# Transformer layer with adaptive modulation, gated linear recurrence, forget-gate attention and MLP

A Trainium2 kernel in raw Bass, and a series of changes to it. Each change is traced through the code, then its result is given.

The kernel streams most weights through four `raw` slots; ACT copies each unit into `w_hi`, DVE or Pool forms the remainder `w_lo`, and PE multiplies with both halves into eight PSUM banks grouped as `SET_P` and `SET_Q`. Most of `w_ada` travels in the same stream; DVE accumulates its rows into the two halves of `acc`, `column_job` or `row_job` sums a half into a bank, and DVE takes the result as scales, shifts or gates. Units 0 to 17 feed the recurrence, and eight projection groups of eight units feed the gate branch and the queries, keys and values; attention, the output projection and an MLP in eight chunks follow. Each engine runs its own instruction stream, and hand-placed semaphore waits alone order buffers, slots and banks between them.

## The inputs

The reference program's inputs, by name, type and shape:

~~~text
x: float32 [1, 512, 2048]
c: float32 [1, 2048]
w_ada: float32 [1, 2048, 12288]
b_ada: float32 [1, 12288]
g_pre_mix: float32 [1, 2048]
g_post_mix: float32 [1, 2048]
g_pre_mlp: float32 [1, 2048]
g_post_mlp: float32 [1, 2048]
w_in: float32 [1, 2048, 5128]
conv_w: float32 [1, 4, 1024]
conv_b: float32 [1, 1024]
w_rg: float32 [1, 16, 64, 64]
b_rg: float32 [1, 1024]
w_ig: float32 [1, 16, 64, 64]
b_ig: float32 [1, 1024]
lru_lambda: float32 [1, 1024]
b_forget: float32 [1, 8]
g_lru_out: float32 [1, 1024]
g_att_out: float32 [1, 1024]
w_out: float32 [1, 2048, 2048]
w_ff1: float32 [1, 2048, 8192]
w_ff2: float32 [1, 8192, 2048]
~~~

## The kernel

This version passes the check below. Parts that the changes do not touch are left out, as marked.

~~~python
from contextlib import ExitStack
import concourse.bass as bass
from concourse import mybir
F32 = mybir.dt.float32
F32R = mybir.dt.float32r
ALU = mybir.AluOpType
ACT = mybir.ActivationFunctionType
AX = mybir.AxisListType.X
P = 128
EPS = 1e-6
LRU_C = 8.0
MASKED = -1e30
RING = 4
COLS = 512
LAG = 3
def hybrid_layer(nc, x, c, w_ada, b_ada, g_pre_mix, g_post_mix, g_pre_mlp, g_post_mlp, w_in, conv_w, conv_b,
                 w_rg, b_rg, w_ig, b_ig, lru_lambda, b_forget, g_lru_out, g_att_out, w_out, w_ff1, w_ff2, out):
    S, D = x.shape[1], x.shape[2]
    D_LRU, D_ATT, D_FF = conv_b.shape[1], g_att_out.shape[1], w_ff1.shape[2]
    HEADS = b_forget.shape[1]
    DH = D_ATT // HEADS
    CW = conv_w.shape[1]
    LB = w_rg.shape[2]
    KT = D // P
    NT = S // P
    CT = D_LRU // P
    CHUNKS = 8
    FT = D_FF // CHUNKS // P
    assert (S, D, DH, KT, NT, CT, FT, CW, HEADS, LB) == (512, 2048, 128, 16, 4, 8, 8, 4, 8, 64)
    x2 = x.rearrange("b s d -> (b s) d")
    out2 = out.rearrange("b s d -> (b s) d")
    w_ada2, w_in2, w_out2, w_ff12, w_ff22 = (w.rearrange("l k n -> (l k) n") for w in (w_ada, w_in, w_out, w_ff1, w_ff2))
    U_LAST = 2 * KT // 2
    U_PROJ = U_LAST + 2
    U_ATT = U_PROJ + 8 * 8
    U_OUT = U_ATT + HEADS
    U_MLP = U_OUT + 24
    PER_CHUNK = 32
    U_LOOP = U_MLP + PER_CHUNK
    REST = [(2, 0), (0, 1), (1, 1), (2, 1), (3, 0), (3, 1)]
    def ada_after(n):
        if U_PROJ <= n < U_ATT:
            return 1 + (n >= U_ATT - 8)
        return 2 * (U_OUT + 3 <= n < U_OUT + 15 or U_MLP + 8 <= n < U_MLP + 24)
    stream, main_pos, ada_pos, ada_of = [], {}, {}, {}
    for n in range(U_LOOP):
        main_pos[n] = len(stream)
        stream.append(("w", n))
        ada_of[n] = []
        for _ in range(ada_after(n)):
            a = len(ada_pos)
            ada_of[n].append(a)
            ada_pos[a] = len(stream)
            stream.append(("ada", a))
    POS_LOOP = len(stream)
    assert len(ada_pos) == 16 * 8 and PER_CHUNK % RING == 0
    COLUMNS_AT = {1: 6, 2: 4, 3: 4, 4: 4, 5: 4, 6: 4, 7: 2}
    ADA_COL = [base * D + g * COLS for base in (4, 3, 2, 5) for g in range(4)]
    def place(pos):
        return pos % RING, 16 * (pos // RING + 1)
    def chunk_raw(ck, j):
        if isinstance(ck, int) and ck == 0:
            return place(main_pos[U_MLP + j])
        slot, count = place(POS_LOOP + j)
        return slot, count + (ck - 1) * (16 * PER_CHUNK // RING)
    def unit(n):
        return (*place(main_pos[n]), n % RING)
    def lo_count(n):
        return n // 2 + 1 if n < U_LAST else n - 7
    with ExitStack() as ctx:
        def sb(name, shape, dt=F32):
            return ctx.enter_context(nc.sbuf_tensor(name, shape, dt))
        def sem(name):
            return ctx.enter_context(nc.semaphore(name))
        def overlay(*specs):
            with ExitStack() as phase:
                return [phase.enter_context(nc.sbuf_tensor(n, s, d)) for n, s, d in specs]
# ... lines 78 to 96 left out
        G_PRE_MIX, G_PRE_MLP, CONVW, CONVB, B_RG, B_IG, LAMBDA, G_LRU, G_ATT = 0, 16, 32, 64, 72, 80, 88, 96, 104
# ... lines 98 to 100 left out
        _, h_lo, hs, rg, ig, ut, wrg, wig, a_sq, sq = overlay(
            ("pad2", [P, KT, COLS], F32), ("h_lo", [P, KT, COLS], F32R), ("hs", [P, CT, COLS], F32),
            ("rg", [P, CT, COLS], F32), ("ig", [P, CT, COLS], F32), ("ut", [P, CT, COLS], F32),
            ("wrg", [P, CT, P], F32), ("wig", [P, CT, P], F32), ("a_sq", [P, 2, COLS], F32), ("sq", [P, COLS], F32))
        yl_hi, yl_lo, ya_hi, ya_lo, yacc, qT, kT, vv, LP, PT, nF, nFm = overlay(
            ("yl_hi", [P, CT, COLS], F32R), ("yl_lo", [P, CT, COLS], F32R), ("ya_hi", [P, HEADS, COLS], F32R),
            ("ya_lo", [P, HEADS, COLS], F32R), ("yacc", [P, NT, 2, COLS], F32), ("qT", [P, HEADS, S], F32),
# ... lines 108 to 119 left out
        banks = [ctx.enter_context(nc.psum_tensor(f"bank{b}", [P, COLS], F32)) for b in range(8)]
        SET_P, SET_Q = banks[:4], banks[4:]
        f_scr = nc.dram_tensor("f_scratch", [HEADS, S], F32, kind="Internal").ap()
        x1_scr = nc.dram_tensor("x1_scratch", [S, D], F32, kind="Internal").ap()
# ... lines 124 to 169 left out
        def col(base, i=0, n=1):
            return vcol[:, base + i:base + i + n]
        block = ctx.enter_context(nc.Block())
        SCORE_AT = {3: (banks[4], 0), 2: (banks[5], 0), 0: (banks[5], 3 * P), 1: (banks[6], 0)}
        LP_AT = [0, P, 3 * P, 6 * P]
        PT_PSUM = {0: (banks[4], 0), 1: (banks[5], 0), 3: (banks[5], 3 * P), 2: (banks[6], 0)}
        PT_AT = {0: 0, 1: 4 * P, 3: 7 * P, 2: 8 * P}
        GATE2_AFTER = (12, 18, 21, 26)
        @block.sync
        def _(sp):
            def slot_free(pos):
# ... lines 181 to 187 left out
                else:
                    sp.wait_ge(lo_ready, lo_count(n))
            def rows(w, r0, c0, tall=2, cols=COLS):
                return w[r0:r0 + tall * P, c0:c0 + cols].rearrange("(k p) n -> p k n", p=P)
            def source(n):
# ... lines 193 to 207 left out
            def mlp_source(ck, j):
                if j < 16:
                    g, v = divmod(j, 8)
                    return w_ff12[v * 2 * P:(v + 1) * 2 * P, bass.ds(ck * (FT * P) + g * COLS, COLS)].rearrange("(k p) n -> p k n", p=P)
                g, v = divmod(j - 16, 4)
                return w_ff22[bass.ds(ck * (FT * P) + v * 2 * P, 2 * P), g * COLS:(g + 1) * COLS].rearrange("(k p) n -> p k n", p=P)
            def load_init(m):
                if m:
                    sp.wait_ge(acc_first, m)
                parts = ((D + m * 256, 0, 256), (m * 256, 256, 256)) if m < 8 else ((ADA_COL[m - 8], 0, COLS),)
                for c0, at, width in parts:
                    sp.dma_start(acc_init[0:1, at:at + width], b_ada[0:1, c0:c0 + width]).then_inc(init_in, 16)
            def load(pos):
                slot, _ = place(pos)
# ... lines 222 to 253 left out
            def chunk(ck):
                for j in range(PER_CHUNK):
                    slot, _ = chunk_raw(1, j)
                    sp.wait_ge(lo_ready, ck * PER_CHUNK + (U_MLP + j - RING - 7))
                    sp.dma_start(raw[:, slot].rearrange("p (k n) -> p k n", k=2), mlp_source(ck, j)).then_inc(raw_in[slot], 16)
# ... lines 259 to 266 left out
        def _(pe):
            def unit_ready(n):
                if n < U_LAST and n % 2:
                    pe.wait_ge(lo_pool, n // 2 + 1)
                else:
                    pe.wait_ge(lo_ready, lo_count(n))
            def w_tile(slot, k, width=COLS):
                return (w_hi[:, slot, k * width:(k + 1) * width], w_lo[:, slot, k * width:(k + 1) * width])
            def feature_major(bank_of, w, act_hi, act_lo, kt, n_kt, blocks=range(4)):
                hi, lo = w
                for m in blocks:
                    b, cols = bank_of[m], slice(m * P, (m + 1) * P)
                    pe.matmul(b[:, :], lo[:, cols], act_hi[:, kt, :], start=(kt == 0), stop=False)
                    pe.matmul(b[:, :], hi[:, cols], act_lo[:, kt, :], start=False, stop=False)
                    last = pe.matmul(b[:, :], hi[:, cols], act_hi[:, kt, :], start=False, stop=(kt == n_kt - 1))
                return last
            def token_major(bank_of, w, act_hi, act_lo, kt, n_kt):
                hi, lo = w
                for t in range(NT):
                    b, tok = bank_of[t], slice(t * P, (t + 1) * P)
                    pe.matmul(b[:, :], act_lo[:, kt, tok], hi, start=(kt == 0), stop=False)
                    pe.matmul(b[:, :], act_hi[:, kt, tok], lo, start=False, stop=False)
                    last = pe.matmul(b[:, :], act_hi[:, kt, tok], hi, start=False, stop=(kt == n_kt - 1))
                return last
            def sums_ready(m):
                if m < 8:
                    pe.wait_ge(gst_used, 2 * (m + 1))
                else:
                    pe.wait_ge(ada_used, 8 * (m - 7))
            def column_job(m, bank):
                sums_ready(m)
                for b in range(4):
                    last = pe.matmul(bank[:, b:b + 1], acc[:, m % 2, b * P:(b + 1) * P], ones[:, 0:1], start=True, stop=True)
                last.then_inc(acc_read, 1)
            def row_job(m, bank):
                sums_ready(m)
                pe.matmul(bank[:, :], ones[:, :], acc[:, m % 2, :], start=True, stop=True).then_inc(acc_read, 1)
            def stats_job(bank):
                for t in range(NT):
                    last = pe.matmul(bank[:, t:t + 1], ssq[:, t * P:(t + 1) * P], ones[:, 0:1], start=True, stop=True)
                last.then_inc(row_done, 1)
# ... lines 308 to 318 left out
            for j in range(8):
                pe.wait_ge(mod_read, j) if j else pe.wait_ge(vcol_ready, 1)
                column_job(j, banks[7])
                if j == 0:
                    pe.wait_ge(xt_copied, KT)
                for n, group, blocks in ((2 * j, SET_P, range(4)), (2 * j + 1, SET_Q, range(3))):
# ... lines 325 to 328 left out
                    last.then_inc(unit_used, 1)
            pe.wait_ge(mod_read, 8)
            for n in (U_LAST, U_LAST + 1):
                unit_ready(n)
                for k in range(8):
                    last = feature_major([banks[7]], w_tile(n % RING, k, P), h_hi, h_lo, 8 * (n - U_LAST) + k, KT, range(1))
                last.then_inc(unit_used, 1)
            def gates(ch):
                pe.wait_ge(conv_done, ch + 1)
                if ch < 2:
                    pe.wait_ge(u_copied, 6 + 2 * ch)
                else:
                    pe.wait_ge(sig_done, 2 * (ch - 1))
                b = 4 + 2 * (ch % 2)
                pe.matmul(banks[b][:, :], wrg[:, ch, :], hs[:, ch, :], start=True, stop=True)
                pe.matmul(banks[b + 1][:, :], wig[:, ch, :], hs[:, ch, :], start=True, stop=True).then_inc(z_done, 1)
            GATES_AFTER = {U_PROJ: [0], U_PROJ + 1: [1], U_PROJ + 2: [2], U_PROJ + 3: [3], U_PROJ + 5: [4, 5], U_PROJ + 7: [6, 7]}
            pe.wait_ge(gw_in, 64)
            for gi in range(8):
                bank_of = (SET_P, SET_Q)[gi % 2]
                other = (SET_Q, SET_P)[gi % 2][0]
                if gi >= 2:
                    pe.wait_ge(mod_read, 8 + gi - 1)
                if gi == 0:
                    pe.wait_ge(u_copied, 4)
                elif gi == 1:
                    pe.wait_ge(sig_done, 16)
                elif gi in (2, 3):
                    pe.wait_ge(gelu_done, 4 * (gi - 1))
                elif gi in (4, 5):
                    pe.wait_ge(q_copied, 4 * (gi - 3))
                else:
                    bank_of = (SET_Q, SET_P)[gi % 2]
                    other = (SET_P, SET_Q)[gi % 2][1]
                    if gi == 6:
                        pe.wait_ge(k_copied, 4)
                        pe.wait_ge(wf_lo_ready, 1)
                        for kt in range(KT):
                            last = feature_major([banks[0]], (wf_hi[:, kt, :], wf_lo[:, kt, :]), h_hi, h_lo, kt, KT, range(1))
                        last.then_inc(f_done, 1)
                        pe.wait_ge(k_copied, 8)
                    else:
                        pe.wait_ge(f_read, 1)
                        pe.wait_ge(row_std, 1)
                for v in range(8):
                    n = U_PROJ + 8 * gi + v
                    unit_ready(n)
                    for k in range(2):
                        w = w_tile(n % RING, k)
                        if gi < 6:
                            last = feature_major(bank_of, w, h_hi, h_lo, 2 * v + k, KT)
                        else:
                            last = token_major(bank_of, w, h_hi, h_lo, 2 * v + k, KT)
                    last.then_inc(unit_used, 1)
                    for ch in GATES_AFTER.get(n, []):
                        gates(ch)
                    if gi and v == COLUMNS_AT[gi]:
                        for s, count in {1: [(gelu_done, 4)], 2: [(gelu_done, 8)], 3: [(q_copied, 4)], 4: [(q_copied, 8)],
                                         5: [(k_copied, 4)], 6: [(k_copied, 4)], 7: [(v_copied, 4)]}[gi]:
                            pe.wait_ge(s, count)
                        column_job(8 + gi - 1, other)
                    if gi == 6 and v == 6:
                        pe.wait_ge(ssq_done, CT)
                        stats_job(banks[2])
                    if gi == 7 and v == 6:
                        pe.wait_ge(mod_read, 8 + 7)
                        column_job(8 + 7, banks[6])
            def scores(h):
                if h == 0:
                    pe.wait_ge(q_copied, HEADS)
                    pe.wait_ge(k_copied, HEADS)
                    pe.wait_ge(v_copied, 4)
                    pe.wait_ge(mod_read, 8 + 8)
                else:
                    pe.wait_ge(pt_copied, 3 * h)
                for i in (1, 0, 2, 3):
                    n_keys = (i + 1) * P
                    b, c0 = SCORE_AT[i]
                    last = pe.matmul(b[:, c0:c0 + n_keys], qT[:, h, i * P:(i + 1) * P], kT[:, h, 0:n_keys], start=True, stop=True)
                    if i != 0:
                        last.then_inc(score_done, 1)
            def turn_probs(h):
                pe.wait_ge(prob_ready, 4 * (h + 1))
                for j in (2, 1, 3, 0):
                    b, c0 = PT_PSUM[j]
                    for i in range(j, NT):
                        last = pe.transpose(b[:, c0 + (i - j) * P:c0 + (i - j + 1) * P],
                                            LP[:, LP_AT[i] + j * P:LP_AT[i] + (j + 1) * P], ident[:, :])
                    if j != 1:
# ... lines 418 to 428 left out
            def beside_attention(h, k):
                g, v = divmod(h, 4)
                n = U_ATT + h
                if k == 0:
                    unit_ready(n)
# ... lines 434 to 474 left out
            def turn_x1(kt):
                pe.wait_ge(x1diag_ready, NT)
                if kt >= 4:
                    pe.wait_ge(h2_lo_ready, kt - 3)
                else:
                    pe.wait_ge(y_sum, 16)
# ... lines 481 to 484 left out
            def chunk(ck, first=False):
# ... lines 486 to 493 left out
                for j in range(PER_CHUNK):
                    if j == 8:
                        pe.wait_ge(h2_lo_ready, KT) if first else pe.wait_ge(y2_done, ck * 16)
                    elif j == 16:
                        pe.wait_ge(relu_done, ck * 8 + 4)
# ... lines 499 to 513 left out
                    for k in range(2):
                        w = w_tile(slot_of(j), k)
                        if j < 16:
                            kt = 2 * (j % 8) + k
                            if first and j < 8:
                                pe.wait_ge(h2_lo_ready, kt + 1)
                            last = feature_major((SET_P, SET_Q)[j // 8], w, h_hi, h_lo, kt, KT)
                        else:
# ... lines 522 to 540 left out
        def _(act):
            steps = [0]
            def step(ins):
                ins.then_inc(act_step, 1)
                steps[0] += 1
                act.wait_ge(act_step, steps[0])
            def hi_part(n):
                slot, count, s = unit(n)
                act.wait_ge(raw_in[slot], count)
                if n >= RING:
                    act.wait_ge(unit_used, n - RING + 1)
                act.activation(w_hi[:, s], raw[:, slot], ACT.Copy).then_inc(hi_ready, 1)
# ... lines 553 to 582 left out
            for j in range(8):
                act.wait_ge(mod_read, j + 1)
                for kt in (2 * j, 2 * j + 1):
                    act.activation(h_hi[:, kt, :], xnT[:, kt, :], ACT.Identity, bias=S1[:, kt:kt + 1],
# ... lines 587 to 589 left out
            def copy_u(ch):
                act.activation(ut[:, ch, :], banks[ch][:, :], ACT.Copy).then_inc(u_copied, 1)
            def sigmoids(ch):
                act.wait_ge(z_done, ch + 1)
                b = 4 + 2 * (ch % 2)
                act.activation(rg[:, ch, :], banks[b][:, :], ACT.Sigmoid, bias=col(B_RG, ch)).then_inc(sig_done, 1)
                act.activation(ig[:, ch, :], banks[b + 1][:, :], ACT.Sigmoid, bias=col(B_IG, ch)).then_inc(sig_done, 1)
            def decay(ch):
                act.wait_ge(kp_ready, 1)
                act.wait_ge(sig_done, 2 * ch + 1)
                act.activation(ut[:, ch, :], rg[:, ch, :], ACT.Tanh, scale=lam[:, 6, ch:ch + 1])
                step(act.activation(rg[:, ch, :], rg[:, ch, :], ACT.Exp, scale=lam[:, 7, ch:ch + 1]))
                if ch >= 2:
                    act.wait_ge(m_ready, ch - 1)
                act.activation(a_sq[:, ch % 2, :], rg[:, ch, :], ACT.Square).then_inc(decay_ready, 1)
            def root(ch):
                act.wait_ge(m_ready, ch + 1)
                act.activation(ut[:, ch, :], ut[:, ch, :], ACT.Sqrt).then_inc(root_ready, 1)
            def gelu(ch):
                act.wait_ge(unit_used, U_PROJ + (8 if ch < 4 else 16))
                act.wait_ge(bx_ready, ch + 1)
                act.activation(ut[:, ch, :], banks[ch][:, :], ACT.Gelu_apprx_tanh).then_inc(gelu_done, 1)
            for n in range(U_LAST, U_ATT + LAG):
# ... lines 613 to 618 left out
                if done == U_PROJ:
                    act.wait_ge(unit_used, U_PROJ)
                    copy_u(CT - 1)
                e = n - U_PROJ
# ... lines 623 to 649 left out
                if e == 6 * 8 + 3:
                    act.wait_ge(f_done, 1)
                    act.wait_ge(bf_in, 16)
                    act.wait_ge(ssq_done, CT)
                    act.activation(ut[0:HEADS, 0, :], banks[0][0:HEADS, :], ACT.Identity, bias=bf[:, :]).then_inc(f_read, 1)
                    act.wait_ge(f_read, 1)
# ... lines 656 to 669 left out
            def exps(h):
                for e, i in enumerate((1, 0, 2, 3)):
                    act.wait_ge(neg_max, 4 * h + e + 1)
                    n_keys = (i + 1) * P
                    act.activation(LP[:, LP_AT[i]:LP_AT[i] + n_keys], LP[:, LP_AT[i]:LP_AT[i] + n_keys], ACT.Exp,
                                   bias=stat[:, NM + i:NM + i + 1], accum_out=stat[:, ES + i:ES + i + 1]).then_inc(exp_done, 1)
            def copy_pt(h):
                if h:
                    act.wait_ge(pv_done, h)
                for e, (b, c0, width, dst) in enumerate(((banks[6], 0, 2 * P, PT_AT[2]), (banks[5], 0, 4 * P, PT_AT[1]),
                                                         (banks[4], 0, 4 * P, PT_AT[0]))):
                    act.wait_ge(pt_done, 3 * h + e + 1)
                    act.activation(PT[:, dst:dst + width], b[:, c0:c0 + width], ACT.Copy).then_inc(pt_copied, 1)
            def head_out(h):
                act.wait_ge(pv_done, h + 1)
                if h:
                    act.wait_ge(att_ssq, h)
                act.activation(g_row[:, :], banks[7][:, :], ACT.Square).then_inc(ya_sq, 1)
                act.activation(ya_hi[:, h, :], banks[7][:, :], ACT.Copy, scale=col(G_ATT, h)).then_inc(ya_hi_ready, 1)
            def copy_half(bank_of, dst):
                for t in range(NT):
                    act.activation(dst(t), bank_of[t][:, :], ACT.Copy, scale=stat[:, RL + t:RL + t + 1]).then_inc(half_copied, 1)
            act.wait_ge(row_ready, 1)
            for h in range(HEADS):
# ... lines 694 to 698 left out
                if h % 4 == 3:
                    act.wait_ge(unit_used, U_ATT + h + 1)
                    if h == 3:
                        act.wait_ge(yl_lo_ready, CT)
# ... lines 703 to 735 left out
            def modulate(kt):
                act.wait_ge(x1t_done, kt + 1)
                act.activation(h_hi[:, kt, :], SET_Q[kt % 4][:, :], ACT.Identity, bias=S2[:, kt:kt + 1],
                               scale=A2[:, kt:kt + 1]).then_inc(h2_hi_ready, 1)
# ... lines 740 to 748 left out
            def hi_of_chunk(ck, j):
                slot, count = chunk_raw(ck, j)
                act.wait_ge(raw_in[slot], count)
                act.wait_ge(unit_used, ck * PER_CHUNK + (U_MLP + j - RING + 1))
                act.activation(w_hi[:, (U_MLP + j) % RING], raw[:, slot], ACT.Copy).then_inc(hi_ready, 1)
# ... lines 754 to 762 left out
            def final_squares(g):
                for t in range(NT):
                    act.wait_ge(y2_done, 16 * (CHUNKS - 1) + 4 * g + t + 1)
                    if g or t:
                        act.wait_ge(f_ssq, 4 * g + t)
                    act.activation(junk3[:, :], y2[:, t, g * COLS:(g + 1) * COLS], ACT.Square,
                                   accum_out=stat[:, FS + 4 * t + g:FS + 4 * t + g + 1]).then_inc(f_ssq, 1)
# ... lines 770 to 781 left out
        def _(dve):
            steps = [0]
            def step(ins):
                ins.then_inc(dve_step, 1)
                steps[0] += 1
                dve.wait_ge(dve_step, steps[0])
            def lo_part(n):
                slot, _, s = unit(n)
                dve.wait_ge(hi_ready, n + 1)
                dve.tensor_tensor(w_lo[:, s], raw[:, slot], w_hi[:, s].bitcast(F32), ALU.subtract).then_inc(lo_ready, 1)
            def log1p_part(e, d, s, s2, q):
                step(dve.tensor_scalar(d, e, 2.0, None, ALU.add))
# ... lines 794 to 821 left out
            def start_sums(j, half):
                dve.wait_ge(gst_in[half], 32 * (j + 1))
                weigh_rows(j, 8 * half, [gst[half][:, r].rearrange("p a b -> p (a b)") for r in range(8)],
                           gst_used, 2 * j + half + 1)
            def ada_unit(a):
                cg, r = divmod(a, 8)
                slot, count = place(ada_pos[a])
                dve.wait_ge(raw_in[slot], count)
                weigh_rows(8 + cg, 2 * r, [raw[:, slot, 0:COLS], raw[:, slot, COLS:]], ada_used, a + 1)
            def take_start(j):
                dve.wait_ge(acc_read, j + 1)
                step(dve.scalar_tensor_tensor(A1[:, 2 * j:2 * j + 2], banks[7][:, 0:2], 1.0, col(G_PRE_MIX, 2 * j, 2), ALU.add, ALU.mult))
                dve.tensor_copy(S1[:, 2 * j:2 * j + 2], banks[7][:, 2:4]).then_inc(mod_read, 1)
            def take_columns(cg, bank):
                dve.wait_ge(acc_read, 8 + cg + 1)
                if cg < 4:
                    dve.scalar_tensor_tensor(A2[:, 4 * cg:4 * cg + 4], bank[:, 0:4], 1.0, col(G_PRE_MLP, 4 * cg, 4),
                                             ALU.add, ALU.mult).then_inc(mod_read, 1)
                else:
                    dve.tensor_copy(S2[:, 4 * cg - 16:4 * cg - 12], bank[:, 0:4]).then_inc(mod_read, 1)
            def take_gate(q, bank):
                dve.wait_ge(acc_read, 17 + q)
                dve.wait_ge(gain_in, 16 * (q + 1))
                dst = (G1, G2)[q // 4][:, q % 4 * COLS:(q % 4 + 1) * COLS]
                dve.tensor_tensor(dst, bank[:, :], g_row[:, :], ALU.mult).then_inc(gate_ready, 1)
            def h_low(kt):
                dve.wait_ge(h_sum, kt + 1)
                dve.tensor_tensor(h_lo[:, kt, :], xnT[:, kt, :], h_hi[:, kt, :].bitcast(F32), ALU.subtract).then_inc(h_lo_ready, 1)
            dve.wait_ge(const_ready, 4)
            start_sums(0, 0)
# ... lines 852 to 871 left out
            def conv(ch):
                dve.wait_ge(u_copied, ch + 1)
                o = hs[:, ch, :]
                step(dve.tensor_scalar(o, ut[:, ch, :], col(CONVW, 8 * (CW - 1) + ch), col(CONVB, ch), ALU.mult, ALU.add))
                for d in range(1, CW):
                    ins = dve.scalar_tensor_tensor(o[:, d:], ut[:, ch, 0:S - d], col(CONVW, 8 * (CW - 1 - d) + ch), o[:, d:],
                                                   ALU.mult, ALU.add)
                    if d < CW - 1:
                        step(ins)
                    else:
                        ins.then_inc(conv_done, 1)
            def one_minus_square(ch):
                dve.wait_ge(decay_ready, ch + 1)
                dve.scalar_tensor_tensor(ut[:, ch, :], a_sq[:, ch % 2, :], 1.0, ut[:, ch, :], ALU.add, ALU.mult).then_inc(m_ready, 1)
            def recurrence(ch):
                dve.wait_ge(root_ready, ch + 1)
                dve.wait_ge(ix_ready, ch + 1)
                dve.tensor_tensor(ig[:, ch, :], ut[:, ch, :], ig[:, ch, :], ALU.mult).then_inc(bx_ready, 1)
                dve.wait_ge(bx_ready, ch + 1)
                dve.tensor_tensor_scan(hs[:, ch, :], rg[:, ch, :], ig[:, ch, :], 0.0, ALU.mult, ALU.add).then_inc(scan_done, 1)
            def gate(ch):
                dve.wait_ge(gelu_done, ch + 1)
                dve.wait_ge(scan_done, ch + 1)
                dve.tensor_tensor(hs[:, ch, :], hs[:, ch, :], ut[:, ch, :], ALU.mult).then_inc(y_done, 1)
            def forget():
                dve.wait_ge(f_exp, 1)
                t = lambda i: ut[0:HEADS, i, :]
                log1p_part(t(2), t(3), t(4), t(5), t(6))
                step(dve.tensor_scalar(t(3), t(0), -1.0, 0.0, ALU.mult, ALU.max))
                step(dve.scalar_tensor_tensor(t(4), t(6), 2.0, t(3), ALU.mult, ALU.add))
                step(dve.memset(t(5), 1.0))
                dve.tensor_tensor_scan(t(7), t(5), t(4), 0.0, ALU.mult, ALU.add).then_inc(nf_ready, 1)
            for n in range(U_LAST, U_ATT + LAG):
                lo_part(n)
                for a in ada_of[n]:
                    ada_unit(a)
                e = n - U_PROJ
                if 0 <= e < CT:
                    conv(e)
                for ch in {7: [0, 1, 2, 3], 12: [4, 5, 6, 7]}.get(e, []):
                    one_minus_square(ch)
                if e == 14:
                    for ch in range(CT):
                        recurrence(ch)
                    for ch in range(4):
                        gate(ch)
                if e == 19:
                    for ch in range(4, 8):
                        gate(ch)
                if e == 31:
                    dve.wait_ge(wf_hi_ready, 1)
                    dve.tensor_tensor(wf_lo[:, :, 0:HEADS], wf_raw[:, :, :], wf_hi[:, :, 0:HEADS].bitcast(F32),
                                      ALU.subtract).then_inc(wf_lo_ready, 1)
                if e == 6 * 8 + 3:
                    forget()
                for gi in range(1, 8):
                    if e == 8 * gi + COLUMNS_AT[gi] + LAG:
                        take_columns(gi - 1, (banks[1] if gi == 6 else banks[5]) if gi >= 6 else banks[(4, 0)[gi % 2]])
                if e == 7 * 8 + 2:
                    dve.wait_ge(row_std, 1)
                    dve.reciprocal(stat[:, RL:RL + NT], stat[:, RL:RL + NT]).then_inc(row_ready, 1)
                if e == 7 * 8 + 6 + LAG:
                    take_columns(7, banks[6])
            for ch in range(CT):
                dve.wait_ge(yl_hi_ready, ch + 1)
                dve.scalar_tensor_tensor(yl_lo[:, ch, :], hs[:, ch, :], col(G_LRU, ch), yl_hi[:, ch, :].bitcast(F32),
                                         ALU.mult, ALU.subtract).then_inc(yl_lo_ready, 1)
            def softmax_rows(h):
                dve.wait_ge(nf_in[h % 2], 16 * (h // 2 + 1))
                dve.wait_ge(nfm_ready, h + 1)
                for e, i in enumerate((1, 0, 2, 3)):
                    if i != 0:
                        dve.wait_ge(score_done, 3 * h + {1: 1, 2: 2, 3: 3}[i])
                    else:
                        dve.wait_ge(score_done, 3 * h + 2)
                    b, c0 = SCORE_AT[i]
                    L = LP[:, LP_AT[i]:LP_AT[i] + (i + 1) * P]
                    if i:
                        dve.tensor_tensor(L[:, 0:i * P], b[:, c0:c0 + i * P], nF[:, h % 2, 0:i * P], ALU.add)
                    step(dve.tensor_tensor(L[:, i * P:], b[:, c0 + i * P:c0 + (i + 1) * P], nFm[:, i * P:(i + 1) * P], ALU.add))
                    dve.tensor_reduce(stat[:, NM + i:NM + i + 1], L, AX, ALU.max, negate=True).then_inc(neg_max, 1)
                dve.wait_ge(exp_done, 4 * (h + 1))
                step(dve.reciprocal(stat[:, ES:ES + NT], stat[:, ES:ES + NT]))
                for i in range(NT):
                    L = LP[:, LP_AT[i]:LP_AT[i] + (i + 1) * P]
                    dve.tensor_scalar(L, L, stat[:, ES + i:ES + i + 1], None, ALU.mult).then_inc(prob_ready, 1)
            def head_low(h):
                dve.wait_ge(ya_hi_ready, h + 1)
                dve.scalar_tensor_tensor(ya_lo[:, h, :], banks[7][:, :], col(G_ATT, h), ya_hi[:, h, :].bitcast(F32),
                                         ALU.mult, ALU.subtract).then_inc(ya_lo_ready, 1)
            for h in range(HEADS):
                softmax_rows(h)
                if h:
                    head_low(h - 1)
                lo_part(U_ATT + LAG + h)
            head_low(HEADS - 1)
            def mix_evacuation(r):
                g, _ = REST[r]
# ... lines 970 to 973 left out
                for t in range(NT):
                    dve.scalar_tensor_tensor(yg[:, t, cols], SET_Q[t][:, :] if r % 2 else SET_P[t][:, :], stat[:, RA + t:RA + t + 1],
                                             yacc[:, t, g, :] if g < 2 else yg[:, t, cols], ALU.mult, ALU.add).then_inc(y_sum, 1)
                for t in range(NT):
                    dve.wait_ge(y_sq, e + t + 1)
                    dve.tensor_tensor(yg[:, t, cols], yg[:, t, cols], G1[:, cols], ALU.mult).then_inc(y_gated, 1)
            for n in range(U_OUT + LAG, U_MLP + LAG):
# ... lines 981 to 988 left out
                if done in (11, 15, 19):
                    q = done // 4 - 1
                    take_gate(q, (SET_P, SET_Q)[q % 2][0])
                if done and done % 4 == 0 and REST[done // 4 - 1][1]:
                    mix_evacuation(done // 4 - 1)
            dve.wait_ge(y_gated, 16)
            dve.tensor_reduce(stat[:, YR:YR + NT], stat[:, YS:YS + 4 * NT].rearrange("p (t g) -> p t g", g=4), AX, ALU.add).then_inc(mix_sum, 1)
            dve.wait_ge(mix_std, 1)
            step(dve.reciprocal(stat[:, YR:YR + NT], stat[:, YR:YR + NT]))
            def diagonal(t):
                dve.wait_ge(x1_std, t + 1)
                step(dve.reciprocal(stat[:, X1R_ + t:X1R_ + t + 1], stat[:, X1S + t:X1S + t + 1]))
                dve.tensor_scalar(x1diag[:, t, :], ident[:, :], stat[:, X1R_ + t:X1R_ + t + 1], None, ALU.mult).then_inc(x1diag_ready, 1)
            for t in range(NT):
                dve.wait_ge(xr_in[t], 16)
                src = xr2[:, :] if t == 2 else xr[:, t % 2, :]
                dve.scalar_tensor_tensor(yg[:, t, :], yg[:, t, :], stat[:, YR + t:YR + t + 1], src, ALU.mult, ALU.add).then_inc(x1_done, 1)
                if t:
                    diagonal(t - 1)
            diagonal(NT - 1)
            def modulate(kt):
                dve.wait_ge(h2_hi_ready, kt + 1)
                if kt >= 2:
                    dve.wait_ge(h2_lo_ready, kt - 1)
                m = mtmp[:, kt % 2, :]
                step(dve.tensor_scalar(m, SET_Q[kt % 4][:, :], A2[:, kt:kt + 1], S2[:, kt:kt + 1], ALU.mult, ALU.add))
                dve.tensor_tensor(h_lo[:, kt, :], m, h_hi[:, kt, :].bitcast(F32), ALU.subtract).then_inc(h2_lo_ready, 1)
            def lo_of_chunk(ck, j):
                slot, _ = chunk_raw(ck, j)
                s = (U_MLP + j) % RING
                dve.wait_ge(hi_ready, ck * PER_CHUNK + (U_MLP + j + 1))
                dve.tensor_tensor(w_lo[:, s], raw[:, slot], w_hi[:, s].bitcast(F32), ALU.subtract).then_inc(lo_ready, 1)
            def hidden(ck, g):
                for m in range(4):
                    e = 4 * g + m
                    dve.wait_ge(relu_done, ck * 8 + (e + 1))
                    if e or not (isinstance(ck, int) and ck == 0):
                        dve.wait_ge(u_lo_ready, ck * 8 + e)
                    dve.tensor_tensor(u_full_t[:, :], rt[:, m % 2, :], rt[:, m % 2, :], ALU.mult).then_inc(u_sq, 1)
                    dve.wait_ge(u_sq, ck * 8 + (e + 1))
                    dve.wait_ge(u_hi_ready, ck * 8 + (e + 1))
                    dve.tensor_tensor(u_lo[:, e, :], u_full_t[:, :], u_hi[:, e, :].bitcast(F32), ALU.subtract).then_inc(u_lo_ready, 1)
            def add_out(ck, g, j_end, first=False):
                bank_of = (SET_P, SET_Q)[g % 2]
# ... lines 1033 to 1038 left out
                for t in range(NT):
                    if first:
                        dve.tensor_copy(y2[:, t, cols], bank_of[t][:, :]).then_inc(y2_done, 1)
                    else:
                        dve.tensor_tensor(y2[:, t, cols], bank_of[t][:, :], y2[:, t, cols], ALU.add).then_inc(y2_done, 1)
            def finish_gate(g):
                for t in range(NT):
                    dve.wait_ge(f_ssq, 4 * g + t + 1)
                    cols = slice(g * COLS, (g + 1) * COLS)
                    dve.tensor_tensor(y2[:, t, cols], y2[:, t, cols], G2[:, cols], ALU.mult).then_inc(y2_gated, 1)
            def chunk(ck, j0=LAG, first=False, last=False):
                for j in range(j0, PER_CHUNK):
# ... lines 1051 to 1058 left out
                    if j in (19 + LAG, 23 + LAG, 27 + LAG):
                        add_out(ck, (j - 19 - LAG) // 4, j - LAG + 1, first)
                    if first and j - LAG in GATE2_AFTER:
                        q = GATE2_AFTER.index(j - LAG)
                        take_gate(4 + q, banks[4 * (q % 2)])
                    if last and j in (20 + LAG, 24 + LAG, 28 + LAG):
                        finish_gate((j - 20 - LAG) // 4)
            def next_units(ck):
                for j in range(LAG):
                    lo_of_chunk(ck + 1, j)
                add_out(ck, 3, PER_CHUNK, isinstance(ck, int) and ck == 0)
            for kt in range(KT):
                modulate(kt)
                if kt >= 5 and kt % 2:
                    lo_of_chunk(0, LAG + (kt - 5) // 2)
                    for a in ada_of[U_MLP + LAG + (kt - 5) // 2]:
# ... lines 1075 to 1082 left out
            finish_gate(3)
            dve.tensor_reduce(stat[:, FR:FR + NT], stat[:, FS:FS + 4 * NT].rearrange("p (t g) -> p t g", g=4), AX, ALU.add).then_inc(fin_sum, 1)
            dve.wait_ge(fin_std, 1)
            dve.reciprocal(stat[:, FR:FR + NT], stat[:, FR:FR + NT]).then_inc(fin_std, 1)
# ... lines 1087 to 1089 left out
            for t in range(NT):
                dve.scalar_tensor_tensor(x1r[:, t, :], y2[:, t, :], stat[:, FR + t:FR + t + 1], x1r[:, t, :],
                                         ALU.mult, ALU.add).then_inc(out_ready, 1)
        @block.gpsimd
        def _(pool):
# ... lines 1095 to 1105 left out
            pool.memset(wrg[:, :, :], 0.0).then_inc(gw_zero, 1)
            pool.memset(wig[:, :, :], 0.0).then_inc(gw_zero, 1)
            for j in range(8):
                for kt in (2 * j, 2 * j + 1):
                    pool.wait_ge(h_hi_ready, kt + 1)
                    pool.tensor_scalar(xnT[:, kt, :], xnT[:, kt, :], A1[:, kt:kt + 1], S1[:, kt:kt + 1], ALU.mult,
                                       ALU.add).then_inc(h_sum, 1)
                slot, _, s = unit(2 * j + 1)
                pool.wait_ge(hi_ready, 2 * j + 2)
                pool.tensor_tensor(w_lo[:, s], raw[:, slot], w_hi[:, s].bitcast(F32), ALU.subtract).then_inc(lo_pool, 1)
            for ch in range(CT):
                pool.wait_ge(sig_done, 2 * ch + 2)
                pool.tensor_tensor(ig[:, ch, :], ig[:, ch, :], hs[:, ch, :], ALU.mult).then_inc(ix_ready, 1)
            for ch in range(CT):
                pool.wait_ge(y_done, ch + 1)
                if ch == 0:
                    pool.tensor_tensor(ssq[:, :], hs[:, ch, :], hs[:, ch, :], ALU.mult).then_inc(ssq_done, 1)
                else:
                    pool.wait_ge(ssq_done, ch)
                    pool.tensor_tensor(sq[:, :], hs[:, ch, :], hs[:, ch, :], ALU.mult).then_inc(pool_step, 1)
                    pool.wait_ge(pool_step, 3 + ch)
                    pool.tensor_tensor(ssq[:, :], ssq[:, :], sq[:, :], ALU.add).then_inc(ssq_done, 1)
            pool.wait_ge(ssq_done, CT)
            pool.memset(wf_hi[:, :, :].bitcast(F32), 0.0).then_inc(wf_zero, 1)
            pool.memset(wf_lo[:, :, :].bitcast(F32), 0.0).then_inc(wf_zero, 1)
            def load_nf(h):
                if h >= 2:
                    pool.wait_ge(neg_max, 4 * (h - 1))
                    pool.wait_ge(nfm_ready, h - 1)
                pool.dma_start(nF[:, h % 2, :], f_scr[h:h + 1, :].to_broadcast([P, S])).then_inc(nf_in[h % 2], 16)
            def mask_nf(h):
                pool.wait_ge(nf_in[h % 2], 16 * (h // 2 + 1))
                if h:
                    pool.wait_ge(neg_max, 4 * h)
                pool.tensor_tensor(nFm[:, :].rearrange("p (i k) -> p i k", k=P), nF[:, h % 2, :].rearrange("p (i k) -> p i k", k=P),
                                   causal[:, :].unsqueeze(1).to_broadcast([P, NT, P]), ALU.add).then_inc(nfm_ready, 1)
            pool.wait_ge(nf_ready, 1)
            pool.dma_start(f_scr[:, :], ut[0:HEADS, 7, :]).then_inc(nf_stored, 16)
            pool.wait_ge(nf_stored, 16)
            load_nf(0)
# ... lines 1146 to 1148 left out
            for h in range(HEADS):
# ... lines 1150 to 1157 left out
                else:
                    pool.wait_ge(att_ssq, h)
                    pool.tensor_tensor(ssq[:, :], ssq[:, :], g_row[:, :], ALU.add).then_inc(att_ssq, 1)
            def load_gain(q):
                pool.wait_ge(gate_ready, q) if q else pool.wait_ge(att_ssq, HEADS)
                g = (g_post_mix, g_post_mlp)[q // 4]
                pool.dma_start(g_row[:, :], g[0:1, q % 4 * COLS:(q % 4 + 1) * COLS].to_broadcast([P, COLS])).then_inc(gain_in, 16)
            def load_x(t):
                dst = xr2[:, :] if t == 2 else xr[:, t % 2, :]
                pool.dma_start(dst, x2[t * P:(t + 1) * P, :]).then_inc(xr_in[t], 16)
# ... lines 1168 to 1185 left out
            for t in range(NT):
                pool.dma_start(x1r[:, t, :], x1_scr[t * P:(t + 1) * P, :]).then_inc(x1r_in, 16)
    return nc
_INS = ['x', 'c', 'w_ada', 'b_ada', 'g_pre_mix', 'g_post_mix', 'g_pre_mlp', 'g_post_mlp', 'w_in', 'conv_w', 'conv_b',
        'w_rg', 'b_rg', 'w_ig', 'b_ig', 'lru_lambda', 'b_forget', 'g_lru_out', 'g_att_out', 'w_out', 'w_ff1', 'w_ff2']
def kernel(**inputs):
# ... lines 1192 to 1197 left out
    for name in _INS:
        a = _np.ascontiguousarray(inputs[name])
        arrays[f"in_{name}_dram"] = a
        args.append(nc.dram_tensor(f"in_{name}_dram", a.shape, _mybir.dt.from_np(a.dtype), kind="ExternalInput").ap())
    shape = tuple(inputs["x"].shape)
    args.append(nc.dram_tensor("out_0_dram", shape, _mybir.dt.float32, kind="ExternalOutput").ap())
# ... lines 1204 to 1207 left out
~~~

## The check

Each version is built for the chip and then run in the instruction-level simulator with its race detector on. The run must end, and the outputs must be finite and agree with the reference within bounds. A version can fail by a data race (a PSUM bank conflict among them), a semaphore race, a deadlock, NaN or inf, wrong values, a read of memory that it has not written, or a refusal by the build. The simulator fills memory that was never written with NaN and refuses most reads of bytes that still belong to an earlier tile.

## Change 1, to the kernel above

~~~diff
--- before.py
+++ after.py
@@ -40,7 +40,7 @@
     REST = [(2, 0), (0, 1), (1, 1), (2, 1), (3, 0), (3, 1)]
     def ada_after(n):
         if U_PROJ <= n < U_ATT:
-            return 1 + (n >= U_ATT - 8)
+            return 1 + ((n - U_PROJ) % 8 == 7)
         return 2 * (U_OUT + 3 <= n < U_OUT + 15 or U_MLP + 8 <= n < U_MLP + 24)
     stream, main_pos, ada_pos, ada_of = [], {}, {}, {}
     for n in range(U_LOOP):
@@ -382,7 +382,7 @@
                     last.then_inc(unit_used, 1)
                     for ch in GATES_AFTER.get(n, []):
                         gates(ch)
-                    if gi and v == COLUMNS_AT[gi]:
+                    if gi and v == (6 if gi == 1 else 4):
                         for s, count in {1: [(gelu_done, 4)], 2: [(gelu_done, 8)], 3: [(q_copied, 4)], 4: [(q_copied, 8)],
                                          5: [(k_copied, 4)], 6: [(k_copied, 4)], 7: [(v_copied, 4)]}[gi]:
                             pe.wait_ge(s, count)
@@ -925,7 +925,7 @@
                 if e == 6 * 8 + 3:
                     forget()
                 for gi in range(1, 8):
-                    if e == 8 * gi + COLUMNS_AT[gi] + LAG:
+                    if e == 8 * gi + (6 if gi == 1 else 4) + LAG:
                         take_columns(gi - 1, (banks[1] if gi == 6 else banks[5]) if gi >= 6 else banks[(4, 0)[gi % 2]])
                 if e == 7 * 8 + 2:
                     dve.wait_ge(row_std, 1)
@@ -1121,9 +1121,9 @@
                 if ch == 0:
                     pool.tensor_tensor(ssq[:, :], hs[:, ch, :], hs[:, ch, :], ALU.mult).then_inc(ssq_done, 1)
                 else:
-                    pool.wait_ge(ssq_done, ch)
                     pool.tensor_tensor(sq[:, :], hs[:, ch, :], hs[:, ch, :], ALU.mult).then_inc(pool_step, 1)
                     pool.wait_ge(pool_step, 3 + ch)
+                    pool.wait_ge(ssq_done, ch)
                     pool.tensor_tensor(ssq[:, :], ssq[:, :], sq[:, :], ALU.add).then_inc(ssq_done, 1)
             pool.wait_ge(ssq_done, CT)
             pool.memset(wf_hi[:, :, :].bitcast(F32), 0.0).then_inc(wf_zero, 1)
~~~

The change gives every projection group one extra `ada_unit` at its end, moves the last group's `column_job` and `take_columns` to unit 4, and places Pool's `ssq_done` wait after the `sq` product. Two things are to be checked: whether `column_job` can free each `acc` half without needing an `lo_part` queued behind the `ada_unit` that refills it, and whether each `sq` is read before its overwrite.

With the new `ada_after` a group holds nine ada units, so unit `v` of group `gi` carries `a = 9 * gi + v`. Sums `m = 8 + cg` live in `acc[:, m % 2, :]`. `ada_unit(48)` opens `cg` 6 at n = 61 and refills the half that `column_job(12)` reads. That job follows unit 62, which needs `lo_ready` 55, and `lo_part(62)` is queued behind `ada_unit(48)`. This is a circle, at e = 43.

Pool meets its fault earlier: `gate` raises `y_done` for channels 0 to 3 at e = 14, and Pool is not in the circle. Channel 1 writes `sq`, waits for that product on `pool_step` and for channel 0 on `ssq_done` 1, then issues the add that reads `sq` and posts `ssq_done` 2.

Channel 2 waits for `y_done` 3 and writes `sq` at once; its wait for `ssq_done` 2 stands after the write. The add's read and the overwrite are unordered, a data race. By the Trainium skill's "GPSIMD Engine Reference" each core finishes its own 16 partitions before the next instruction, so this overwrite would not harm a chip.

Verdict: it fails with a data race.

Result: the version failed with a data race.

~~~text
RaceCondition: Single-core race (core 0)
WRITE(sq) without proper synchronization with prior op READ(sq) which is Pool instruction #49, but this WRITE is only synchronized with Pool instructions through #48.
Prior Instruction I-11158 :  PL TensorTensor wait:S[ssq_done]>=1 out=[dt.float32@ssq_set:[[512, 128], [1, 512]]] in=[dt.float32@ssq_set:[[512, 128], [1, 512]], dt.float32@sq_set:[[512, 128], [1, 512]]] op=AluOpType.add  update:S[ssq_done]++1
Current Instruction I-11160 :  PL TensorTensor wait:S[y_done]>=3 out=[dt.float32@sq_set:[[512, 128], [1, 512]]] in=[dt.float32@hs_set+1024:[[4096, 128], [1, 512]], dt.float32@hs_set+1024:[[4096, 128], [1, 512]]] op=AluOpType.mult  update:S[pool_step]++1
~~~

## Change 2, to the kernel above

~~~diff
--- before.py
+++ after.py
@@ -1008,8 +1008,6 @@
             diagonal(NT - 1)
             def modulate(kt):
                 dve.wait_ge(h2_hi_ready, kt + 1)
-                if kt >= 2:
-                    dve.wait_ge(h2_lo_ready, kt - 1)
                 m = mtmp[:, kt % 2, :]
                 step(dve.tensor_scalar(m, SET_Q[kt % 4][:, :], A2[:, kt:kt + 1], S2[:, kt:kt + 1], ALU.mult, ALU.add))
                 dve.tensor_tensor(h_lo[:, kt, :], m, h_hi[:, kt, :].bitcast(F32), ALU.subtract).then_inc(h2_lo_ready, 1)
~~~

The change removes from DVE's `modulate` the wait on `h2_lo_ready` that preceded the write of `mtmp` from the third `kt` on. Two things are to be checked: whether the subtract that reads a half of `mtmp` is done with it before `tensor_scalar` two steps later overwrites it, and whether the `h2_lo_ready` counts in `turn_x1` still cover every read of the `SET_Q` bank it rewrites.

`m = mtmp[:, kt % 2, :]` gives two halves, so the `tensor_scalar` of step kt overwrites what the subtract of step kt - 2 read. Between them stands the `tensor_scalar` of step kt - 1, wrapped in `step`, which ends with `dve.wait_ge(dve_step, steps[0])`. For kt = 2 the order is subtract 0, `tensor_scalar` 1, wait for it, subtract 1, `tensor_scalar` 2. The Trainium skill's page "PSUM — Partial Sum Buffer" gives VectorE a strict FIFO queue. The awaited `tensor_scalar` 1 sits behind subtract 0, so its completion means subtract 0 has read its half.

For kt >= 4 `turn_x1` waits for `h2_lo_ready` at kt - 3, the increment of subtract kt - 4, which belongs to the previous use of `SET_Q[kt % 4]`. That subtract comes after `step` has waited for DVE's read of the bank, and after `dve.wait_ge(h2_hi_ready, kt + 1)` with kt - 4 in place of kt, which is ACT's read. Each step still posts exactly one `h2_lo_ready`, so the counts keep their meaning and both readers are done before PE rewrites the bank.

Verdict: it passes the check.

Result: the version passed the check.

## Change 3, on top of change 2

~~~diff
--- before.py
+++ after.py
@@ -40,7 +40,7 @@
     REST = [(2, 0), (0, 1), (1, 1), (2, 1), (3, 0), (3, 1)]
     def ada_after(n):
         if U_PROJ <= n < U_ATT:
-            return 1 + (n >= U_ATT - 8)
+            return 1 + ((n - U_PROJ) % 8 == 7)
         return 2 * (U_OUT + 3 <= n < U_OUT + 15 or U_MLP + 8 <= n < U_MLP + 24)
     stream, main_pos, ada_pos, ada_of = [], {}, {}, {}
     for n in range(U_LOOP):
@@ -347,8 +347,6 @@
             for gi in range(8):
                 bank_of = (SET_P, SET_Q)[gi % 2]
                 other = (SET_Q, SET_P)[gi % 2][0]
-                if gi >= 2:
-                    pe.wait_ge(mod_read, 8 + gi - 1)
                 if gi == 0:
                     pe.wait_ge(u_copied, 4)
                 elif gi == 1:
@@ -370,6 +368,8 @@
                     else:
                         pe.wait_ge(f_read, 1)
                         pe.wait_ge(row_std, 1)
+                if gi >= 2:
+                    pe.wait_ge(mod_read, 8 + gi - 1)
                 for v in range(8):
                     n = U_PROJ + 8 * gi + v
                     unit_ready(n)
@@ -382,7 +382,7 @@
                     last.then_inc(unit_used, 1)
                     for ch in GATES_AFTER.get(n, []):
                         gates(ch)
-                    if gi and v == COLUMNS_AT[gi]:
+                    if gi and v == (6 if gi == 1 else 4):
                         for s, count in {1: [(gelu_done, 4)], 2: [(gelu_done, 8)], 3: [(q_copied, 4)], 4: [(q_copied, 8)],
                                          5: [(k_copied, 4)], 6: [(k_copied, 4)], 7: [(v_copied, 4)]}[gi]:
                             pe.wait_ge(s, count)
@@ -925,7 +925,7 @@
                 if e == 6 * 8 + 3:
                     forget()
                 for gi in range(1, 8):
-                    if e == 8 * gi + COLUMNS_AT[gi] + LAG:
+                    if e == 8 * gi + (6 if gi == 1 else 4) + LAG:
                         take_columns(gi - 1, (banks[1] if gi == 6 else banks[5]) if gi >= 6 else banks[(4, 0)[gi % 2]])
                 if e == 7 * 8 + 2:
                     dve.wait_ge(row_std, 1)
@@ -1119,9 +1119,9 @@
                 if ch == 0:
                     pool.tensor_tensor(ssq[:, :], hs[:, ch, :], hs[:, ch, :], ALU.mult).then_inc(ssq_done, 1)
                 else:
-                    pool.wait_ge(ssq_done, ch)
                     pool.tensor_tensor(sq[:, :], hs[:, ch, :], hs[:, ch, :], ALU.mult).then_inc(pool_step, 1)
                     pool.wait_ge(pool_step, 3 + ch)
+                    pool.wait_ge(ssq_done, ch)
                     pool.tensor_tensor(ssq[:, :], ssq[:, :], sq[:, :], ALU.add).then_inc(ssq_done, 1)
             pool.wait_ge(ssq_done, CT)
             pool.memset(wf_hi[:, :, :].bitcast(F32), 0.0).then_inc(wf_zero, 1)
~~~

The change respaces the extra `ada_unit` calls, shifts the last group's column work to unit 4, and moves PE's `mod_read` wait and Pool's `ssq_done` wait later. Two things are to be checked: whether `take_columns` has read `banks[0]` before the `wf_hi`/`wf_lo` matmuls write it, and whether `column_job` can free each `acc` half without an `lo_part` queued behind the `ada_unit` that refills it.

`column_job(12, other)` writes `banks[0]` in group 5, and `take_columns(4, banks[0])` reads it at e = 47. At `gi == 6` the `wf_hi`/`wf_lo` matmuls now stand above the `mod_read` wait, behind no waits of that group but `k_copied` 4 and `wf_lo_ready` 1, so that read is not ordered before them.

With nine ada units a group, `ada_unit(48)` falls at n = 61 and refills the `acc` half of `column_job(12)`. That job follows unit 62, whose `lo_part(62)` is queued behind `ada_unit(48)`: a circle at e = 43, so PE never reaches the group 6 matmuls.

A third place comes before both. `gate` posts `y_done` for channels 0 to 3 at e = 14, and Pool, outside the circle, goes on. Channel 1's add reads `sq` and posts `ssq_done` 2. Channel 2 then writes `sq` after `y_done` 3 alone; the moved `pool.wait_ge(ssq_done, ch)` follows that write, and the last `pool_step` wait reaches no further than channel 1's product. Nothing orders the read before the overwrite, a data race. Each Pool core finishes its own 16 partitions first, so this overwrite would not harm a chip.

Verdict: it fails with a data race.

Result: the version failed with a data race.

~~~text
RaceCondition: Single-core race (core 0)
WRITE(sq) without proper synchronization with prior op READ(sq) which is Pool instruction #49, but this WRITE is only synchronized with Pool instructions through #48.
Prior Instruction I-11144 :  PL TensorTensor wait:S[ssq_done]>=1 out=[dt.float32@ssq_set:[[512, 128], [1, 512]]] in=[dt.float32@ssq_set:[[512, 128], [1, 512]], dt.float32@sq_set:[[512, 128], [1, 512]]] op=AluOpType.add  update:S[ssq_done]++1
Current Instruction I-11146 :  PL TensorTensor wait:S[y_done]>=3 out=[dt.float32@sq_set:[[512, 128], [1, 512]]] in=[dt.float32@hs_set+1024:[[4096, 128], [1, 512]], dt.float32@hs_set+1024:[[4096, 128], [1, 512]]] op=AluOpType.mult  update:S[pool_step]++1
~~~

## Change 4, to the kernel above

~~~diff
--- before.py
+++ after.py
@@ -946,9 +946,11 @@
                         dve.wait_ge(score_done, 3 * h + 2)
                     b, c0 = SCORE_AT[i]
                     L = LP[:, LP_AT[i]:LP_AT[i] + (i + 1) * P]
+                    nF0 = nF[:, h % 2, i * P:i * P + 1]
                     if i:
-                        dve.tensor_tensor(L[:, 0:i * P], b[:, c0:c0 + i * P], nF[:, h % 2, 0:i * P], ALU.add)
-                    step(dve.tensor_tensor(L[:, i * P:], b[:, c0 + i * P:c0 + (i + 1) * P], nFm[:, i * P:(i + 1) * P], ALU.add))
+                        dve.scalar_tensor_tensor(L[:, 0:i * P], nF[:, h % 2, 0:i * P], nF0, b[:, c0:c0 + i * P], ALU.subtract, ALU.add)
+                    step(dve.scalar_tensor_tensor(L[:, i * P:], nFm[:, i * P:(i + 1) * P], nF0, b[:, c0 + i * P:c0 + (i + 1) * P],
+                                                  ALU.subtract, ALU.add))
                     dve.tensor_reduce(stat[:, NM + i:NM + i + 1], L, AX, ALU.max, negate=True).then_inc(neg_max, 1)
                 dve.wait_ge(exp_done, 4 * (h + 1))
                 step(dve.reciprocal(stat[:, ES:ES + NT], stat[:, ES:ES + NT]))
~~~

The change subtracts `nF0`, the `nF` value at each query block's first position, from the forget bias before `softmax_rows` adds the scores. Two things are to be checked: whether the same `nF0` is subtracted from every key of a row, in both the `nF` and the `nFm` part, and whether `load_nf` leaves the `nF` slot untouched until the added reads of it are done.

`load_nf` broadcasts one row of `f_scr` to all 128 partitions, so `nF0`, column `i * P` of the slot, holds one value for block i. A query is a partition and its keys are the columns of `L`. `scalar_tensor_tensor` forms (in0 - `nF0`) + scores: the first call covers keys 0 to `i * P`, the second covers the last 128 through `nFm`. For i = 0 the second covers all keys. Every key of a row loses the same amount, which the softmax cancels, and `neg_max` is taken from the shifted `L`. Masked entries stay near -1e30. Each call has a single PSUM tensor, `b`.

The slot of head h is refilled for h + 2. `load_nf(h)` with h >= 2 first waits for `neg_max` at `4 * (h - 1)`, all four reductions of every head up to h - 2; for h = 2 that is 4. Each reduction follows `step`, which waits for the second call, and the first call stands ahead of that one in DVE's strict FIFO queue. Both new reads of `nF0` are therefore finished before the DMA writes the slot.

Verdict: it passes the check.

Result: the version passed the check.

## Change 5, to the kernel above

~~~diff
--- before.py
+++ after.py
@@ -347,8 +347,6 @@
             for gi in range(8):
                 bank_of = (SET_P, SET_Q)[gi % 2]
                 other = (SET_Q, SET_P)[gi % 2][0]
-                if gi >= 2:
-                    pe.wait_ge(mod_read, 8 + gi - 1)
                 if gi == 0:
                     pe.wait_ge(u_copied, 4)
                 elif gi == 1:
~~~

The change removes the `mod_read` wait with which PE began each projection group from the third on. Two things are to be checked: whether the remaining waits hold each group's first matmul into the bank of the previous `column_job` until `take_columns` has read it, and whether they hold the `f_done` matmuls into `banks[0]` until the columns put there in the group before have been read.

In group 1 `column_job(8, other)` writes `banks[0]` after unit 6. DVE reads it with `take_columns(0, banks[0])` at e = 8 + 6 + 3 = 17, behind `lo_part(35)`, and posts `mod_read` 9, the count PE used to await at `gi` 2. Group 2 accumulates into `SET_P`, whose first bank is `banks[0]`. PE's remaining waits there are `gelu_done` 4, already passed before that column job, and `unit_ready(34)`, `lo_ready` 27. DVE posts the latter at e = 16, one trip before its read. PE can therefore run unit 34 into `banks[0]`, overwriting the four columns, while DVE has yet to read them. Nothing orders the two: the engines conflict on one bank and `A2` can receive wrong values.

The later groups take columns at e = 23, 31, 39, 47 and 55, ahead of the next group's first `lo_part`. The `f_done` matmuls call no `unit_ready`: `k_copied` 4 and `wf_lo_ready` 1 do not cover `take_columns(4, banks[0])` at e = 47. That second fault lies in group 6; group 2 breaks first.

Verdict: it fails with a data race.

Result: the version failed with a data race.

~~~text
PsumBankConflict: PSUM bank conflict (core 0): DVE READ(bank0) and the earlier PE WRITE(bank0) both use PSUM bank 0, partitions 0-31, and nothing orders them: the earlier instruction is PE instruction #900 and engine DVE is only synchronized with PE instructions through #861. Two engines may not access one 2048-byte PSUM bank within the same 32-partition quadrant at the same time, reads included and whether or not their bytes overlap (here partitions 0-127 on PE and 0-127 on DVE): the bank is one single-ported RAM per partition and the hardware does not arbitrate. On trn2 the NEFF runs to completion and NRT reports TRAINIUM_NC_ERROR_TYPE_PSUM_COLLISION (NRT_EXEC_COMPLETED_WITH_ERR, code 1004), a colliding read can return corrupted data and a colliding Activation or DVE write is mostly dropped; measured for every pairing of a PE write, an Activation read or write and a DVE read or write in one block, clean across quadrants and across banks. Order the two with a semaphore wait, or put them on different banks. (neuron-cc's scheduler fences such pairs, in a pass concourse does not run; Tile serializes the accesses to each PSUM bank.)
[cut]
~~~
